# Rework of the adaLN row prefetch in the FFN phases: issuing queue, buffer rotation and step spacing

A Trainium2 kernel in Tile, reviewed for correctness before it was run.

## The reference

~~~python
import math
import jax, jax.numpy as jnp
from jax import lax
import numpy as np
D_MODEL = 1024
BATCH = 1
SEQ = 512
DEPTH = 2
CHUNK = 64
Q_BLOCK = 128
N_A_LAYERS = DEPTH // 2
N_B_LAYERS = DEPTH - N_A_LAYERS
SSM_GROUP = 16
SSM_GROUPS = D_MODEL // SSM_GROUP
SSM_STATE = 64
DT_MIN = 0.001
DT_MAX = 0.1
N_HEADS = 16
QK_NOPE_DIM = 64
QK_ROPE_DIM = 32
V_HEAD_DIM = 64
Q_LORA_RANK = 256
KV_LORA_RANK = 256
ROPE_THETA = 10000.0
ATTN_SCALE = 1.0 / math.sqrt(QK_NOPE_DIM + QK_ROPE_DIM)
D_FF = ((8 * D_MODEL + 3 * 256 - 1) // (3 * 256)) * 256
EPS = 1e-6
kernel_name = "yoco_s5_mla_adaln_encoder"
def rms_norm(x, g):
    xf = x.astype(jnp.float32)
    y = xf * lax.rsqrt(jnp.mean(xf * xf, axis=-1, keepdims=True) + EPS)
    return (y * g.astype(jnp.float32)).astype(x.dtype)
def modulate(h, shift, scale):
    return h * (1.0 + scale[:, None, :]) + shift[:, None, :]
def rope_cos_sin(positions):
    inv = 1.0 / (ROPE_THETA ** (jnp.arange(0, QK_ROPE_DIM, 2, dtype=jnp.float32) / QK_ROPE_DIM))
    ang = positions.astype(jnp.float32)[..., None] * inv
    return jnp.cos(ang), jnp.sin(ang)
def apply_rope(x, cos, sin):
    shape = cos.shape[:2] + (1,) * (x.ndim - 3) + cos.shape[-1:]
    cos = cos.reshape(shape)
    sin = sin.reshape(shape)
    x1, x2 = jnp.split(x.astype(jnp.float32), 2, axis=-1)
    return jnp.concatenate([x1 * cos - x2 * sin, x1 * sin + x2 * cos], axis=-1).astype(x.dtype)
def _complex_linear_combine(e1, e2):
    a1r, a1i, b1r, b1i = e1
    a2r, a2i, b2r, b2i = e2
    ar = a1r * a2r - a1i * a2i
    ai = a1r * a2i + a1i * a2r
    br = a2r * b1r - a2i * b1i + b2r
    bi = a2r * b1i + a2i * b1r + b2i
    return (ar, ai, br, bi)
def s5_mixer(h, lam_re, lam_im, log_dt, b_re, b_im, c_re, c_im, d_skip, w_glu, b_glu):
    bsz, s_len, d = h.shape
    f32 = jnp.float32
    lr = lam_re.astype(f32)
    li = lam_im.astype(f32)
    dt = jnp.exp(log_dt.astype(f32))[:, None]
    mag = jnp.exp(lr * dt)
    ab_re = mag * jnp.cos(li * dt)
    ab_im = mag * jnp.sin(li * dt)
    den = lr * lr + li * li
    nr = ab_re - 1.0
    ni = ab_im
    f_re = (nr * lr + ni * li) / den
    f_im = (ni * lr - nr * li) / den
    br = b_re.astype(f32)
    bi = b_im.astype(f32)
    bb_re = f_re[..., None] * br - f_im[..., None] * bi
    bb_im = f_re[..., None] * bi + f_im[..., None] * br
    cr = c_re.astype(f32)
    ci = c_im.astype(f32)
    n_chunks = s_len // CHUNK
    u = h.astype(f32).reshape(bsz, n_chunks, CHUNK, SSM_GROUPS, SSM_GROUP).transpose(1, 0, 2, 3, 4)
    def chunk_step(carry, u_c):
        s_re, s_im = carry
        bu_re = jnp.einsum('blgp,gnp->blgn', u_c, bb_re)
        bu_im = jnp.einsum('blgp,gnp->blgn', u_c, bb_im)
        a_re = jnp.broadcast_to(ab_re, bu_re.shape)
        a_im = jnp.broadcast_to(ab_im, bu_im.shape)
        pa_re, pa_im, loc_re, loc_im = lax.associative_scan(
            _complex_linear_combine, (a_re, a_im, bu_re, bu_im), axis=1)
        st_re = loc_re + pa_re * s_re[:, None] - pa_im * s_im[:, None]
        st_im = loc_im + pa_re * s_im[:, None] + pa_im * s_re[:, None]
        y = jnp.einsum('blgn,gpn->blgp', st_re, cr) - jnp.einsum('blgn,gpn->blgp', st_im, ci)
        return (st_re[:, -1], st_im[:, -1]), y
    init = (jnp.zeros((bsz, SSM_GROUPS, SSM_STATE), f32), jnp.zeros((bsz, SSM_GROUPS, SSM_STATE), f32))
    _, y = lax.scan(chunk_step, init, u)
    y = y.transpose(1, 0, 2, 3, 4).reshape(bsz, s_len, d)
    y = (y + d_skip.astype(f32) * h.astype(f32)).astype(h.dtype)
    g = jax.nn.gelu(y)
    return g * jax.nn.sigmoid(g @ w_glu + b_glu)
def shared_mla_kv(hk, cos, sin, w_kv_a, kv_a_norm_g, w_kv_b, k_nope_norm_g, k_rope_norm_g):
    bsz, s_len, _ = hk.shape
    kv_a = hk @ w_kv_a
    c_kv, k_rope = jnp.split(kv_a, [KV_LORA_RANK], axis=-1)
    c_kv = rms_norm(c_kv, kv_a_norm_g)
    kv = (c_kv @ w_kv_b).reshape(bsz, s_len, N_HEADS, QK_NOPE_DIM + V_HEAD_DIM)
    k_nope, v = jnp.split(kv, [QK_NOPE_DIM], axis=-1)
    k_nope = rms_norm(k_nope, k_nope_norm_g)
    k_rope = apply_rope(rms_norm(k_rope, k_rope_norm_g), cos, sin)
    return k_nope, k_rope, v
def mla_attention(h, cos, sin, k_nope, k_rope, v, w_dq, q_norm_g, w_uq, q_nope_norm_g, q_rope_norm_g, w_o):
    bsz, s_len, _ = h.shape
    q = rms_norm(h @ w_dq, q_norm_g) @ w_uq
    q = q.reshape(bsz, s_len, N_HEADS, QK_NOPE_DIM + QK_ROPE_DIM)
    q_nope, q_rope = jnp.split(q, [QK_NOPE_DIM], axis=-1)
    q_nope = rms_norm(q_nope, q_nope_norm_g)
    q_rope = apply_rope(rms_norm(q_rope, q_rope_norm_g), cos, sin)
    n_blocks = s_len // Q_BLOCK
    qn_b = q_nope.reshape(bsz, n_blocks, Q_BLOCK, N_HEADS, QK_NOPE_DIM).transpose(1, 0, 2, 3, 4)
    qr_b = q_rope.reshape(bsz, n_blocks, Q_BLOCK, N_HEADS, QK_ROPE_DIM).transpose(1, 0, 2, 3, 4)
    key_chunk = jnp.arange(s_len) // CHUNK
    def block_attn(args):
        qn, qr, blk = args
        s = (jnp.einsum('bqhd,bkhd->bhqk', qn, k_nope, preferred_element_type=jnp.float32)
             + jnp.einsum('bqhr,bkr->bhqk', qr, k_rope, preferred_element_type=jnp.float32)) * ATTN_SCALE
        q_chunk = (blk * Q_BLOCK + jnp.arange(Q_BLOCK)) // CHUNK
        mask = q_chunk[:, None] >= key_chunk[None, :]
        s = jnp.where(mask[None, None], s, -1e30)
        p = jax.nn.softmax(s, axis=-1)
        return jnp.einsum('bhqk,bkhd->bqhd', p.astype(v.dtype), v)
    o = lax.map(block_attn, (qn_b, qr_b, jnp.arange(n_blocks)))
    o = o.transpose(1, 0, 2, 3, 4).reshape(bsz, s_len, N_HEADS * V_HEAD_DIM)
    return o @ w_o
def swiglu(h, w_gate, w_up, w_down):
    return (jax.nn.silu(h @ w_gate) * (h @ w_up)) @ w_down
def setup_inputs(seed: int = 0) -> dict:
    key = jax.random.key(seed)
    ks = iter(jax.random.split(key, 48))
    f32 = jnp.float32
    D, F, G, N, P = D_MODEL, D_FF, SSM_GROUPS, SSM_STATE, SSM_GROUP
    NA, NB = N_A_LAYERS, N_B_LAYERS
    def nrm(shape, scale):
        return jax.random.normal(next(ks), shape, f32) * scale
    def gain(shape):
        return 1.0 + 0.02 * jax.random.normal(next(ks), shape, f32)
    x = jax.random.normal(next(ks), (BATCH, SEQ, D), f32)
    c = jax.random.normal(next(ks), (BATCH, D), f32)
    offsets = jax.random.randint(next(ks), (BATCH, 1), 0, 4096, dtype=jnp.int32)
    positions = offsets + jnp.arange(SEQ, dtype=jnp.int32)[None, :]
    n_idx = jnp.arange(N, dtype=f32)
    inputs = {
        "x": x, "c": c, "positions": positions,
        "ada_w": nrm((DEPTH, D, 6 * D), 0.5 * D ** -0.5),
        "ada_b": nrm((DEPTH, 6 * D), 0.02),
        "norm1_g": gain((DEPTH, D)),
        "norm2_g": gain((DEPTH, D)),
        "ffn_w_gate": nrm((DEPTH, D, F), D ** -0.5),
        "ffn_w_up": nrm((DEPTH, D, F), D ** -0.5),
        "ffn_w_down": nrm((DEPTH, F, D), F ** -0.5),
        "s5_lam_re": -0.5 + 0.01 * jax.random.normal(next(ks), (NA, G, N), f32),
        "s5_lam_im": math.pi * n_idx[None, None, :] + 0.01 * jax.random.normal(next(ks), (NA, G, N), f32),
        "s5_log_dt": jax.random.uniform(next(ks), (NA, G), f32, math.log(DT_MIN), math.log(DT_MAX)),
        "s5_b_re": nrm((NA, G, N, P), P ** -0.5),
        "s5_b_im": nrm((NA, G, N, P), P ** -0.5),
        "s5_c_re": nrm((NA, G, P, N), N ** -0.5),
        "s5_c_im": nrm((NA, G, P, N), N ** -0.5),
        "s5_d": nrm((NA, D), 1.0),
        "s5_w_glu": nrm((NA, D, D), D ** -0.5),
        "s5_b_glu": nrm((NA, D), 0.02),
        "kv_ada_w": nrm((D, 2 * D), 0.5 * D ** -0.5),
        "kv_ada_b": nrm((2 * D,), 0.02),
        "kv_norm_g": gain((D,)),
        "w_kv_a": nrm((D, KV_LORA_RANK + QK_ROPE_DIM), D ** -0.5),
        "kv_a_norm_g": gain((KV_LORA_RANK,)),
        "w_kv_b": nrm((KV_LORA_RANK, N_HEADS * (QK_NOPE_DIM + V_HEAD_DIM)), KV_LORA_RANK ** -0.5),
        "k_nope_norm_g": gain((QK_NOPE_DIM,)),
        "k_rope_norm_g": gain((QK_ROPE_DIM,)),
        "mla_w_dq": nrm((NB, D, Q_LORA_RANK), D ** -0.5),
        "mla_q_norm_g": gain((NB, Q_LORA_RANK)),
        "mla_w_uq": nrm((NB, Q_LORA_RANK, N_HEADS * (QK_NOPE_DIM + QK_ROPE_DIM)), Q_LORA_RANK ** -0.5),
        "mla_q_nope_norm_g": gain((NB, QK_NOPE_DIM)),
        "mla_q_rope_norm_g": gain((NB, QK_ROPE_DIM)),
        "mla_w_o": nrm((NB, N_HEADS * V_HEAD_DIM, D), (N_HEADS * V_HEAD_DIM) ** -0.5),
    }
    return inputs
def reference(x, c, positions, ada_w, ada_b, norm1_g, norm2_g, ffn_w_gate, ffn_w_up, ffn_w_down,
              s5_lam_re, s5_lam_im, s5_log_dt, s5_b_re, s5_b_im, s5_c_re, s5_c_im, s5_d, s5_w_glu, s5_b_glu,
              kv_ada_w, kv_ada_b, kv_norm_g, w_kv_a, kv_a_norm_g, w_kv_b, k_nope_norm_g, k_rope_norm_g,
              mla_w_dq, mla_q_norm_g, mla_w_uq, mla_q_nope_norm_g, mla_q_rope_norm_g, mla_w_o):
    cos, sin = rope_cos_sin(positions)
    c_act = jax.nn.silu(c)
    k_nope = k_rope = v = None
    for l in range(DEPTH):
        shift1, scale1, gate1, shift2, scale2, gate2 = jnp.split(c_act @ ada_w[l] + ada_b[l], 6, axis=-1)
        if l == N_A_LAYERS:
            k_shift, k_scale = jnp.split(c_act @ kv_ada_w + kv_ada_b, 2, axis=-1)
            hk = modulate(rms_norm(x, kv_norm_g), k_shift, k_scale)
            k_nope, k_rope, v = shared_mla_kv(hk, cos, sin, w_kv_a, kv_a_norm_g, w_kv_b,
                                              k_nope_norm_g, k_rope_norm_g)
        h = modulate(rms_norm(x, norm1_g[l]), shift1, scale1)
        if l < N_A_LAYERS:
            mix = s5_mixer(h, s5_lam_re[l], s5_lam_im[l], s5_log_dt[l], s5_b_re[l], s5_b_im[l],
                           s5_c_re[l], s5_c_im[l], s5_d[l], s5_w_glu[l], s5_b_glu[l])
        else:
            j = l - N_A_LAYERS
            mix = mla_attention(h, cos, sin, k_nope, k_rope, v, mla_w_dq[j], mla_q_norm_g[j], mla_w_uq[j],
                                mla_q_nope_norm_g[j], mla_q_rope_norm_g[j], mla_w_o[j])
        x = x + gate1[:, None, :] * mix
        h = modulate(rms_norm(x, norm2_g[l]), shift2, scale2)
        x = x + gate2[:, None, :] * swiglu(h, ffn_w_gate[l], ffn_w_up[l], ffn_w_down[l])
    return x
_drawn_inputs = setup_inputs
def setup_inputs(seed=0):
    import zlib
    import numpy as np
    out = dict(_drawn_inputs(seed))
    spreads = {}
    factors = {'norm1_g': 8.0,
     'norm2_g': 6.417,
     's5_lam_re': 200.0,
     's5_lam_im': 3.351,
     's5_log_dt': 3.891,
     's5_b_re': 4.957,
     's5_b_im': 4.801,
     's5_c_re': 4.854,
     's5_c_im': 4.933,
     's5_b_glu': 8.0,
     'kv_ada_b': 8.0,
     'kv_norm_g': 8.0,
     'kv_a_norm_g': 8.0,
     'k_nope_norm_g': 8.0,
     'k_rope_norm_g': 8.0,
     'mla_q_norm_g': 8.0,
     'mla_q_nope_norm_g': 22.721,
     'mla_q_rope_norm_g': 22.112}
    for name, (base, spread) in spreads.items():
        noise = np.random.default_rng([zlib.crc32(name.encode()), seed]).standard_normal(out[name].shape)
        drawn = base * np.exp(spread * noise) if base else spread * noise
        out[name] = __import__('jax').numpy.asarray(drawn.astype(out[name].dtype))
    for name, factor in factors.items():
        out[name] = (out[name] * factor).astype(out[name].dtype)
    return out
~~~

## The kernel before

This version passed the check below.

Parts that the change does not touch are left out, as marked.

~~~python
import heapq
import itertools
from contextlib import ExitStack
import numpy as np
import concourse.bass as bass
import concourse.tile as tile
from concourse import mybir
from concourse.masks import make_identity
F32 = mybir.dt.float32
F32R = mybir.dt.float32r
I32 = mybir.dt.int32
AF = mybir.ActivationFunctionType
ALU = mybir.AluOpType
AX = mybir.AxisListType
P = 128
D = 1024
S = 512
F = 2816
KT = D // P
FT = F // P
H = 16
NOPE = 64
ROPE = 32
VD = 64
QK = NOPE + ROPE
EPS = 1e-6
SCALE = float(np.float32(1.0 / np.sqrt(QK)))
MAGIC = 12582912.0
NEG = -1e30
SIN_C = [1.0, -1.66666666e-01, 8.33333188e-03, -1.98409588e-04, 2.75255616e-06, -2.38893151e-08]
COS_C = [1.0, -0.5, 4.16666651e-02, -1.38888676e-03, 2.47998825e-05, -2.71811842e-07]
EXP_C = [1.0, 0.5, 1.66666667e-01, 4.16666667e-02, 8.33333333e-03, 1.38888889e-03, 1.98412698e-04]
ARENA = 128
# ... lines 34 to 41 left out
class Trunk:
    def __init__(self, ctx, tc, io, out, dbg=None):
# ... lines 44 to 49 left out
        self.low = self.nc.vector
        self.clock, self.due, self.order = 0.0, [], itertools.count()
        self.const = ctx.enter_context(tc.tile_pool(name="const", bufs=1))
        self.ring = ctx.enter_context(tc.tile_pool(name="ring", bufs=3))
        self.tmp = ctx.enter_context(tc.tile_pool(name="tmp", bufs=2))
        self.psum = None
        self.banks(ps=2, pb=2, tb=3, ac=1)
        self.xT = self.const.tile([P, KT, S], F32, tag="xT", name="xT")
# ... lines 58 to 61 left out
    def banks(self, **split):
# ... lines 63 to 65 left out
        self.psum = self.tc.tile_pool(name=self.name("psum"), bufs=1, space=bass.MemoryType.PSUM, reuse_waits="tile")
# ... lines 67 to 76 left out
    def ps(self, tag="ps"):
        return self.psum_.tile([P, 512], F32, tag=tag, name=self.name(tag), bufs=self.split_[tag])
    def at(self, kb, shape, dt=F32):
# ... lines 80 to 84 left out
        return self.placed[key]
    def tiles(self, kb, n, dt=F32R):
        return [self.at(kb + 2 * k, [P, S], dt) for k in range(n)]
    def tick(self, us):
        self.clock += us
        while self.due and self.due[0][0] <= self.clock:
            heapq.heappop(self.due)[2]()
    def later(self, us, fn):
        heapq.heappush(self.due, (self.clock + us, next(self.order), fn))
    def chain(self, steps):
        left = list(steps)
        def go():
            left.pop(0)[1]()
            if left:
                self.later(left[0][0], go)
        self.later(left[0][0], go)
        return left
    def settle(self, left, n=0):
# ... lines 103 to 108 left out
    def cst(self, shape, dt=F32, name="c"):
        nm = self.name(name)
        return self.const.tile(shape, dt, tag=nm, name=nm)
    def dump(self, key, ap):
        if key in self.dbg:
            self.nc.sync.dma_start(out=self.dbg[key], in_=ap)
    def mul(self, eng, out, a, b):
        return eng.tensor_tensor(out=out, in0=a, in1=b, op=ALU.mult)
# ... lines 117 to 125 left out
    def expm1(self, pool, x, n, want_exp=True):
        v = self.nc.vector
        it = iter(range(9))
        t = lambda dt=F32: pool.tile([P, n], dt, tag=f"e{next(it)}", name=self.name("e"))
# ... lines 130 to 143 left out
    def sincos(self, pool, ang, n):
        v = self.nc.vector
        it = iter(range(9))
        t = lambda: pool.tile([P, n], F32, tag=f"sc{next(it)}", name=self.name("t"))
# ... lines 148 to 163 left out
    def rsqrt(self, pool, ss, n, inv_d, tag):
        v = self.nc.vector
        var = pool.tile([P, n], F32, tag=tag + "v", name=self.name("var"))
        sh = pool.tile([P, n], I32, tag=tag + "s", name=self.name("sh"))
        y = pool.tile([P, n], I32, tag=tag + "y", name=self.name("y"))
        t = pool.tile([P, n], F32, tag=tag + "t", name=self.name("t"))
# ... lines 170 to 200 left out
    def vectors(self, pool):
        nc, io = self.nc, self.io
        rows = pool.tile([P, P], F32, tag="rows_a", name="rows_a")
        at = 0
        for key, n in (("norm1_g", 16), ("norm2_g", 16), ("kv_norm_g", 8), ("s5_b_glu", 8), ("kv_a_norm_g", 2), ("mla_q_norm_g", 2)):
            ap = io[key]
            src = ap.rearrange("(r p) -> r p", p=P) if len(ap.shape) == 1 else ap.rearrange("l (r p) -> (l r) p", p=P)
            nc.scalar.dma_start(out=rows[at:at + n], in_=src)
            at += n
        rows_b = pool.tile([P, P], F32, tag="rows_b", name="rows_b")
# ... lines 211 to 222 left out
    def ada_rows(self, jobs, place):
        nc, v = self.nc, self.nc.vector
        tiles, self.put_off = {}, []
        def load(n, k):
            src, col0, _ = jobs[n]
            tiles[n, k] = place(n, k)
            nc.sync.dma_start(out=tiles[n, k], in_=src[k * P:(k + 1) * P, col0:col0 + 1024])
        def pair(n, i):
            if i == 0:
                self.rows_acc = self.ps("ac")
            ks = (2 * i, 2 * i + 1)
            ws = [tiles.pop((n, k)) for k in ks]
            last = None
            for j in (3, 2, 1, 0):
# ... lines 237 to 239 left out
        def close(at):
            row = self.tmp.tile([P, 512], F32, tag="t1", name=self.name("adrow"))
# ... lines 242 to 248 left out
                return
            col = self.cst([P, 8], name="adcol")
            nc.scalar.copy(out=col, in_=pt)
            self.put_off.append(lambda: v.tensor_tensor(out=cols(self.mod), in0=col.rearrange("a (m h) -> a m h", h=2),
                                                        in1=cols(self.adab), op=ALU.add))
        steps = []
        for n, (_, _, at) in enumerate(jobs):
            steps += [lambda n=n, i=i: pair(n, i) for i in range(4)]
            steps.append(lambda at=at: close(at))
        return load, steps
    def ada_jobs(self, jobs, w, new, ahead=3):
        nc, v = self.nc, self.nc.vector
        loads = [(src[k * P:(k + 1) * P, col0:col0 + n * P], n) for src, col0, at, n in jobs for k in range(KT)]
        tiles, ends = [], []
        def load():
            if loads:
                src, n = loads.pop(0)
                tiles.append(w(n))
                nc.sync.dma_start(out=tiles[-1], in_=src)
        def product(at, n, k):
            x = tiles.pop(0)
            if k == 0:
                self.acc_ = new(n)
            acc = self.acc_
            if k == 0:
                v.tensor_scalar(out=acc, in0=x, scalar1=self.csil[:, 0:1], scalar2=None, op0=ALU.mult)
            else:
                v.scalar_tensor_tensor(out=acc, in0=x, scalar=self.csil[:, k:k + 1], in1=acc, op0=ALU.mult, op1=ALU.add)
            load()
            if k == KT - 1:
                for a in range(0, n, 4):
                    t = self.tmp.tile([P, 16, 32], F32, tag="t1", name=self.name("at"))
                    v.transpose(out=t.rearrange("a b c -> a (b c)"), in_=acc[:, a * P:(a + 4) * P])
                    if not ends:
                        self.part_ = self.const.tile([P, 8, 4], F32, tag="part", name=self.name("part"), bufs=2)
                    o = at + a - (ends[0] if ends else at)
                    v.tensor_reduce(out=self.part_[:, o:o + 4].rearrange("a m b -> a (m b)"), in_=t, axis=AX.X, op=ALU.add)
                    ends.append(at + a)
                if len(ends) == 2:
                    self.later(3.0, flush)
        def flush():
            if not ends:
                return
            lo, n = ends[0], 4 * len(ends)
            ends.clear()
            pt = self.ps("st")[:, 0:n]
            with self.tc.issue_after(self.last_mm):
# ... lines 296 to 298 left out
        for _ in range(ahead):
            yield load
        for _, _, at, n in jobs:
            for k in range(KT):
                yield lambda at=at, n=n, k=k: product(at, n, k)
        yield flush
    def turned(self, x, half, t, u):
        g = self.nc.gpsimd
        both = lambda a: a.unsqueeze(1).to_broadcast([P, 2, 32])
        self.mul(g, t, x, x)
        self.add(g, u, t[:, 0], t[:, 1])
        self.mul(g, u, u, half)
        self.sub(g, u, half, u)
        self.mul(g, t, x, both(u))
        self.add(g, x, x, t)
# ... lines 314 to 325 left out
    def s5(self, ada):
# ... lines 327 to 329 left out
        with ExitStack() as es:
            sp = es.enter_context(tc.tile_pool(name="s5c", bufs=1))
            early = Scratch(self, W0 + 24)
            wait = lambda ins: tc.issue_after(ins.ins)
            t32 = lambda nm: early.tile([P, 32], F32, tag=nm)
            lam = early.tile([96, P], F32, tag="lam", name="lam")
            nc.sync.dma_start(out=lam[0:32].rearrange("a (b n) -> a b n", b=2),
                              in_=io["s5_lam_re"].rearrange("o (b a) n -> a (o b) n", b=2))
            nc.sync.dma_start(out=lam[32:64].rearrange("a (b n) -> a b n", b=2),
                              in_=io["s5_lam_im"].rearrange("o (b a) n -> a (o b) n", b=2))
            ldt = sp.tile([96, 2], F32, tag="ldt", name="ldt")
            nc.sync.dma_start(out=ldt[64:96], in_=io["s5_log_dt"].rearrange("o (b a) -> a (o b)", b=2))
            braw = self.at(U0, [32, 2, 2, 1024])
            nc.sync.dma_start(out=braw[:, 0], in_=io["s5_b_re"].rearrange("o (b a) n p -> a (o b) (n p)", b=2))
            nc.sync.dma_start(out=braw[:, 1], in_=io["s5_b_im"].rearrange("o (b a) n p -> a (o b) (n p)", b=2))
            craw = self.at(V0, [P, 2, 2, 4, 64])
            for i, key in enumerate(("s5_c_re", "s5_c_im")):
                nc.sync.dma_start(out=craw[:, i], in_=io[key].rearrange("o (b t a) p n -> (o a p) b t n", b=2, t=4))
            xj = self.at(X0, [P, 8, 512])
            xv = io["x"].rearrange("o (c j) (h f) -> h (o c) j f", j=8, h=2)
            for h in range(2):
                nc.sync.dma_start(out=xj[h * 64:(h + 1) * 64], in_=xv[h])
            def place(n, k):
                if k % 4 < 3 and (n > 1 or k < 4):
                    return self.ring.tile([P, 1024], F32, tag="raw", name=self.name("adaw"), bufs=3)
                if k % 4 == 3 and (n > 1 or k < 4):
                    return sp.tile([P, 1024], F32, tag="adaw", name=self.name("adaw"))
                return self.at(V0 + 28 if k == 7 else V0 + 12 + 4 * (k - 4), [P, 1024])
            parts = len(ada)
            load, ada = self.ada_rows(ada, place)
            loads = iter([(n, k) for n in range(parts) for k in range(KT)])
            fetch = lambda n=1: [load(*x) for x in itertools.islice(loads, n)]
            ada = iter(ada)
            count = itertools.count()
            def step(n=1):
                for f in itertools.islice(ada, n):
                    f()
                    part, i = divmod(next(count), 5)
                    if i < 4 and not (part == 1 and i > 1):
                        fetch(2)
# ... lines 370 to 374 left out
            lt = early.tile([P, 96], F32, tag="lt", name="lt")
# ... lines 376 to 403 left out
            pw = sp.tile([P, 9, 2, 32], F32, tag="pw", name="pw")
            pw_r, pw_i = pw[:, :, 0], pw[:, :, 1]
            pw_s, pw_d = (sp.tile([P, 9, 32], F32, tag=n, name=n) for n in ("pw_s", "pw_d"))
# ... lines 407 to 424 left out
            pt = lambda n: [early.tile([P, 4, 2, 32], F32, tag=n + i) for i in "12"]
# ... lines 426 to 448 left out
            sel = sp.tile([P, 2, 2], F32, tag="sel", name="sel")
# ... lines 450 to 454 left out
            r8 = sp.tile([P, 32], F32, tag="r8", name="r8")
# ... lines 456 to 458 left out
            rr = [sp.tile([P, 8, 64], F32, tag=f"rr{i}", name=f"rr{i}") for i in range(2)]
            half = t32("half")
            g.memset(half, 0.5)
            for t in rr:
                g.memset(t[:, :, 0:1], 0.0)
            one, far = (sp.tile([P, 9, 2, 32], F32, tag=n, name=n) for n in ("one", "far"))
            early.kb = V0 + 24
            tmp2, gt = [early.tile([P, 2, 32], F32, tag=n) for n in ("g1", "g2")], pt("gt")
            x = one[:, 1]
            a = early.tile([P, 2, 32], F32, tag="cs")
            g.tensor_copy(out=a[:, 0], in_=cs)
            g.tensor_copy(out=a[:, 1], in_=sn)
            for _ in range(3):
# ... lines 472 to 475 left out
                a = x
            self.turned(x, half, tmp2[0], tmp2[1][:, 0])
            self.powers(g, one, gt)
            (one_c, one_s), (far_c, far_s) = ([t[:, :, i] for i in range(2)] for t in (one, far))
            tn = lambda n: sp.tile([P, 9, 32], F32, tag=n, name=n)
# ... lines 481 to 493 left out
            turns = [[sp.tile([P, 8, 64], F32, tag=t, name=t) for t in ("tc", "ts")],
                     *([self.at(X0 + kb + 2 * i, [P, 8, 64]) for i in range(2)] for kb in (8, 4))]
            def tables(q):
# ... lines 497 to 502 left out
                k1, k2 = (self.tmp.tile([P, 8, 64], F32, tag="t0", name=self.name("k")) for _ in range(2))
# ... lines 504 to 517 left out
            ss = early.tile([P, 8], F32, tag="ss", name="ss")
            for r in range(8):
                junk = self.tmp.tile([P, 512], F32, tag="t1", name=self.name("junk"))
                nc.scalar.activation(out=junk, in_=xj[:, r], func=AF.Square, accum_out=ss[:, r:r + 1])
            pair = early.tile([P, P], F32, tag="pair", name="pair")
# ... lines 523 to 534 left out
            drow = early.tile([8, 4, 2, 16], F32, tag="drow", name="drow")
# ... lines 536 to 539 left out
            eye = early.tile([P, 16], F32, tag="eye", name="eye")
            v.tensor_reduce(out=eye, in_=self.ident.rearrange("k (a p) -> k p a", p=16), axis=AX.X, op=ALU.add)
            dsk = sp.tile([P, 8, 16], F32, tag="dsk", name="dsk")
# ... lines 543 to 545 left out
            dp = es.enter_context(tc.tile_pool(name="s5d", bufs=1, space=bass.MemoryType.DRAM))
            kk = [self.at(X0 + 2 * i, [P, 2, 15, 16]) for i in range(2)]
            tt = [sp.tile([P, 8, 2, 8, 16], F32, tag="tt", name="tt")] + [self.at(W0 + 8 * q, [P, 8, 2, 8, 16]) for q in range(1, 4)]
            def kernels(q):
# ... lines 550 to 561 left out
                kd = dp.tile([8, 2, 16, 15, 16], F32, tag=f"kd{q}", name=f"kd{q}")
# ... lines 563 to 570 left out
            for q in range(8):
# ... lines 572 to 581 left out
                for i in range(2):
# ... lines 583 to 586 left out
                    copied = nc.scalar.copy(out=ww[q // 2][:, i, here].rearrange("a g n -> a (g n)"), in_=pq)
                with wait(done), tc.issue_after(mapped):
                    if q in (0, 2, 3, 4, 5, 6):
                        step()
                with wait(copied):
                    nc.scalar.activation(out=xn[:, :, 7 - q], in_=xj[:, q].rearrange("a (g p) -> a g p", p=16), func=AF.Copy,
                                         scale=rs[:, q:q + 1])
                with wait(done), wait(copied):
                    residual(q // 2, q % 2)
            with wait(turn):
# ... lines 597 to 599 left out
            mc = sp.tile([P, 2, 8], F32, tag="mc", name="mc")
# ... lines 601 to 606 left out
            sgu = sp.tile([P, 2, 32, 2], F32, tag="sgu", name="sgu")
# ... lines 608 to 637 left out
            def turned(q, back):
                z_r, z_i = (t.rearrange("a (g c) -> a g c", c=64) for t in zs[q])
                tc_, ts_ = turns[q % 3]
                m = [self.tmp.tile([P, 8, 64], F32, tag="t1", name=self.name("m")) for _ in range(2)]
# ... lines 642 to 761 left out
            do(inter, 7)
            assert next(ada, None) is None
            self.dump("u", u)
            self.dump("gel", gel)
    def wsplit(self, shape, src, dst=None):
        nc = self.nc
        raw = self.ring.tile(shape, F32, tag="raw", name=self.name("raw"), bufs=3)
        wh, wl = dst or [self.wring.tile(shape, F32R, tag=t, name=self.name(t)) for t in ("wh", "wl")]
        self.last_raw = nc.sync.dma_start(out=raw, in_=src).ins
        flat = lambda t: t.rearrange("a k m -> a (k m)")
        nc.scalar.copy(out=flat(wh), in_=flat(raw))
# ... lines 773 to 776 left out
    def mm3(self, out, lhs, rhs, start, stop):
# ... lines 778 to 781 left out
        self.tick(3 * max(0.107, rhs[0].shape[-1] * 0.000422))
    def split(self, hi, lo, src):
        self.nc.scalar.copy(out=hi, in_=src)
        self.nc.vector.tensor_tensor(out=lo, in0=src, in1=hi.bitcast(F32), op=ALU.subtract)
    def product(self, out, blocks, act, sl):
        at, n = 0, sum(b[0].shape[1] for b in blocks)
# ... lines 788 to 792 left out
    HALVES = (slice(0, 256), slice(256, 512))
    ALL = slice(0, 512)
    def square(self, m, sl):
        nc = self.nc
        n = sl.stop - sl.start
        if m == 0:
            if sl.start == 0:
                self.sums = self.tmp.tile([P, S], F32, tag="sums", name=self.name("sums"), bufs=1)
            nc.scalar.activation(out=self.sums[:, sl], in_=self.xT[:, m, sl], func=AF.Square)
            return
        sq = self.tmp.tile([P, n], F32, tag="t1", name=self.name("sq"))
        nc.scalar.activation(out=sq, in_=self.xT[:, m, sl], func=AF.Square)
        self.add(nc.vector, self.sums[:, sl], self.sums[:, sl], sq)
    def norm(self, sl, parts):
# ... lines 807 to 810 left out
        def rms():
# ... lines 812 to 817 left out
            st["diag"] = self.tmp.tile([P, n, P], F32, tag="diag", name=self.name("diag"), bufs=1)
            for t in range(n):
                nc.vector.tensor_scalar(out=st["diag"][:, t], in0=self.ident, scalar1=r[:, t:t + 1], scalar2=None, op0=ALU.mult)
        def spread():
            st["rb"] = st["ps"][:, 0:w]
            nc.tensor.matmul(st["rb"], lhsT=self.ones, rhs=st["diag"].rearrange("a t p -> a (t p)"), start=True, stop=True)
        return self.chain([(1.7, rms), (3.1, spread)] + [(0.3 if i == 0 else 0.68, lambda f=f: f(st["rb"])) for i, f in enumerate(parts)])
    def gain(self, g, scale):
        t = self.cst([P, 8], name="sg")
        self.nc.vector.scalar_tensor_tensor(out=t, in0=scale, scalar=1.0, in1=g, op0=ALU.add, op1=ALU.mult)
        return t
    def modulate(self, sg, shift, hi, lo, sl):
        nc, v = self.nc, self.nc.vector
        def part(k, rb):
            t = self.tmp.tile([P, sl.stop - sl.start], F32, tag="t0", name=self.name("xs"))
            v.scalar_tensor_tensor(out=t, in0=self.xT[:, k, sl], scalar=sg[:, k:k + 1], in1=rb, op0=ALU.mult, op1=ALU.mult)
            nc.scalar.activation(out=hi[k][:, sl], in_=t, func=AF.Identity, bias=shift[:, k:k + 1])
            self.last_mod = v.scalar_tensor_tensor(out=lo[k][:, sl], in0=t, scalar=shift[:, k:k + 1], in1=hi[k][:, sl].bitcast(F32),
                                                   op0=ALU.add, op1=ALU.subtract).ins
        return [lambda rb, k=k: part(k, rb) for k in range(KT)]
    def residual(self, m, src, gate, sl):
        self.nc.vector.scalar_tensor_tensor(out=self.xT[:, m, sl], in0=src, scalar=gate[:, m:m + 1], in1=self.xT[:, m, sl],
                                            op0=ALU.mult, op1=ALU.add)
    def outputs(self, blocks, act, done, tail, between):
        for m in range(KT - tail):
            pt = self.ps()
            self.product(pt, blocks(m), act, self.ALL)
            done(m, pt, self.ALL)
        last = [(m, self.ps()) for m in range(KT - tail, KT)]
        for h, sl in enumerate(self.HALVES):
            for m, pt in last:
                self.product(pt[:, sl], blocks(m), act, sl)
                done(m, pt[:, sl], sl)
            between(h)
    def spread_out(self, steps, start, every, gate):
        steps = iter(steps)
        def one():
            step = next(steps, None)
            if step:
                with ExitStack() as es:
# ... lines 858 to 861 left out
        def more():
            if one():
                self.later(every, more)
        def rest():
            while one():
                pass
        self.later(start, more)
        return rest
    def glu(self, between):
        nc = self.nc
        hi, lo = self.tiles(0, KT), self.tiles(16, KT)
        order = [0, 4, 1, 5, 2, 6, 3, 7]
        with self.tc.issue_after(self.s5_last.ins):
# ... lines 875 to 877 left out
        def done(m, pt, sl):
            t = self.tmp.tile([P, sl.stop - sl.start], F32, tag="t0", name=self.name("sg"))
# ... lines 880 to 882 left out
            self.square(m, sl)
        def blocks(m):
            dst = [self.at(32 + 8 * m + 4 * i, [P, KT, P], F32R) for i in range(2)] if m < 2 else None
            return [self.wblock(self.io["s5_w_glu"][0], 0, KT, m * P, P, dst)]
        self.outputs(blocks, lambda k: (hi[k], lo[k]), done, 6, between)
    PLACES = ((48, 64, 0, 80), (0, 16, 32, 76))
    def ffn_in(self, l):
        o = l * 48
        hi, lo = (self.tiles(kb, KT) for kb in self.PLACES[l][0:2])
        sg = []
        def part(h):
            if not sg:
                sg.append(self.gain(self.n2g[:, l * 8:(l + 1) * 8], self.mod[:, o + 32:o + 40]))
            sl = self.HALVES[h]
            self.norms[h] = self.norm(sl, self.modulate(sg[0], self.mod[:, o + 24:o + 32], hi, lo, sl))
        return part
    def spare(self, l, i):
        return [self.at((32, 104)[l] + 8 * i + 4 * j, [P, KT, P], F32R) for j in range(2)]
    def ffn(self, l, done, between, extra=()):
        nc, io = self.nc, self.io
        hi, lo, ah, al = (self.tiles(kb, n) for kb, n in zip(self.PLACES[l], (KT, KT, FT, FT)))
        act = lambda k: (hi[k], lo[k])
        rest = self.spread_out(extra, 34.0, 1.8, lambda: (self.last_raw, self.last_mod))
        def after(h):
            if h == 0:
                rest()
            between(h)
        first = range(3)
        for ms in [first] + [(m,) for m in range(len(first), FT)]:
            m0 = ms[0]
            bl = [[self.wblock(io[w][l], 0, KT, m * P, P, self.spare(l, i) if m == 2 else None)
                   for i, w in enumerate(("ffn_w_gate", "ffn_w_up"))] for m in ms]
            pp = [[self.ps(), self.ps()] for m in ms]
            for h, sl in enumerate(self.HALVES if m0 == 0 else (self.ALL,)):
                if m0 == 0:
                    self.settle(self.norms[h])
                for i in range(len(ms)):
                    for b, pt in zip(bl[i], pp[i]):
                        self.product(pt[:, sl], [b], act, sl)
            for i, m in enumerate(ms):
                t = self.tmp.tile([P, S], F32, tag="t0", name=self.name("si"))
# ... lines 924 to 928 left out
        def fin(m, pt, sl):
            self.residual(m, pt, gate, sl)
            done(m, sl)
        self.outputs(blocks, lambda k: (ah[k], al[k]), fin, 2 if l else 3, after)
    def emit_out(self, m, sl):
        self.later(1.5, lambda: self.emit(m, sl))
    def emit(self, m, sl):
        nc = self.nc
# ... lines 937 to 942 left out
        o = self.tmp.tile([P, w // P, P], F32, tag="t1", name=self.name("o"))
        nc.scalar.copy(out=o.rearrange("a t p -> a (t p)"), in_=pt[:, 0:w])
        nc.sync.dma_start(out=self.out[0, sl, m * P:(m + 1) * P].rearrange("(t p) f -> p t f", p=P), in_=o)
    def rope_tables(self, pool):
        nc, io, v = self.nc, self.io, self.nc.vector
        pi = pool.tile([4, P], I32, tag="pi", name="pi")
        nc.sync.dma_start(out=pi, in_=io["positions"].rearrange("o (t p) -> (o t) p", p=P))
        rows = pool.tile([4, P], F32, tag="rows", name="rows")
        v.tensor_copy(out=rows, in_=pi)
        pt = self.ps("st")
        self.transpose(pt[:, 0:4], rows, self.ident[0:4, 0:4])
        pf = pool.tile([P, 4], F32, tag="pf", name="pf")
        v.tensor_copy(out=pf, in_=pt[:, 0:4])
        inv = (np.float32(1.0) / (np.float32(10000.0) ** (np.arange(0, ROPE, 2, dtype=np.float32) / np.float32(ROPE)))).astype(np.float32)
        it = pool.tile([P, 16], F32, tag="inv", name="inv")
        for j in range(16):
            v.memset(it[:, j:j + 1], float(inv[j]))
        ang = pool.tile([P, 4, 16], F32, tag="rang", name="rang")
# ... lines 961 to 963 left out
    def rope_gains(self, pool, g, cs):
        gb = pool.tile([P, ROPE], F32, tag=self.name("rg"), name=self.name("rg"))
        self.nc.sync.dma_start(out=gb, in_=g.partition_broadcast(P))
        out = []
        for i, j in ((0, 0), (1, 1), (1, 0), (0, 1)):
# ... lines 969 to 972 left out
    def rotate(self, eng, tabs, x, y, nh, ts=slice(0, 4)):
# ... lines 974 to 977 left out
        ro = self.tmp.tile([P, 2, *n[1:]], F32, tag="sums", name=self.name("ro"), bufs=1)
        t1, t2 = ro[:, 0], ro[:, 1]
        for y_, p, q, op in ((y1, a, b, self.sub), (y2, c, e, self.add)):
            self.mul(eng, t1, x1, p)
            self.mul(eng, t2, x2, q)
            op(eng, y_, t1, t2)
    def mla_setup(self):
        nc, io, v = self.nc, self.io, self.nc.vector
        pool = Scratch(self, 120)
# ... lines 987 to 990 left out
        for t, key in ((self.gk, io["k_nope_norm_g"]), (self.gq, io["mla_q_nope_norm_g"][0])):
            v.memset(t, 1.0)
            nc.sync.dma_start(out=t[0:NOPE], in_=key.unsqueeze(1))
        v.tensor_scalar(out=self.gq, in0=self.gq, scalar1=-SCALE, scalar2=None, op0=ALU.mult)
    OT = [(64 + 4 * i, 66 + 4 * i) for i in range(4)] + [(120, 122), (124, 126), (80, 82), (84, 86)]
    def mla_in(self):
        nc, io, v = self.nc, self.io, self.nc.vector
        sm = self.sm = self.ctx.enter_context(self.tc.tile_pool(name="mla_s", bufs=1))
        xh, xl = self.tiles(48, KT), self.tiles(64, KT)
        self.ckvT = [self.at(80 + 4 * i, [P, 2, S], F32R) for i in range(2)]
        self.qaT = [self.at(88 + 4 * i, [P, 2, S], F32R) for i in range(2)]
        raws = (self.at(32, [P, 4, 288]), self.at(37, [P, 4, 256]))
        bias = (self.at(41, [P, 288]), self.at(42.125, [P, 256]))
        self.krope = sm.tile([P, 4, 1, ROPE], F32, tag="krope", name="krope")
        ss = sm.tile([P, 3, 4], F32, tag="ss_l", name="ss_l")
        sgs, ws, r1 = [], {}, {}
        def tile_done(m, sl):
            self.square(m, sl)
            self.split(xh[m][:, sl], xl[m][:, sl], self.xT[:, m, sl])
        def weights(i):
            src, width = ((io["w_kv_a"], 288), (io["mla_w_dq"][0], 256))[i]
            shift = self.mod[:, (96, 48)[i]:]
            acc = self.tmp.tile([P, width], F32, tag="t0", name=self.name("acc"))
            ws[i] = []
            for k0, n, dst in (((0, 3, None), (3, 3, None), (6, 2, None)), ((0, 3, [self.at(kb, [P, 3, 256], F32R) for kb in (44, 124)]),
                                                                            (3, 3, None), (6, 2, None)))[i]:
                raw = self.ring.tile([P, n, width], F32, tag="raw", name=self.name("raw"), bufs=3)
                wh, wl = dst or [self.wring.tile([P, n, width], F32R, tag=t, name=self.name(t)) for t in ("wh", "wl")]
                nc.sync.dma_start(out=raw, in_=src[k0 * P:(k0 + n) * P].rearrange("(k p) m -> p k m", p=P))
                for j in range(n):
                    k = k0 + j
# ... lines 1022 to 1024 left out
                    if k == 0:
                        v.tensor_scalar(out=acc, in0=raw[:, j], scalar1=shift[:, 0:1], scalar2=None, op0=ALU.mult)
                    else:
                        v.scalar_tensor_tensor(out=acc, in0=raw[:, j], scalar=shift[:, k:k + 1], in1=acc, op0=ALU.mult, op1=ALU.add)
                    ws[i].append((wh[:, j], wl[:, j]))
            return acc
        def add_up(i, acc):
            width = acc.shape[1]
            pt = self.ps("st")[:, 0:width]
            nc.tensor.matmul(pt, lhsT=self.ones, rhs=acc, start=True, stop=True)
            nc.scalar.copy(out=bias[i], in_=pt)
        def rms(h):
# ... lines 1037 to 1048 left out
        def normed(i, t, pt):
            raw = raws[i][:, t]
            v.scalar_tensor_tensor(out=raw, in0=pt, scalar=r1[t // 2][:, t % 2:t % 2 + 1], in1=bias[i], op0=ALU.mult, op1=ALU.add)
            junk = self.tmp.tile([P, 288], F32, tag="t1", name=self.name("junk"))
# ... lines 1053 to 1055 left out
        def turn(i, h):
# ... lines 1057 to 1061 left out
            for f in range(2):
                hi = dst[0][:, f, h * 256:(h + 1) * 256]
                src = pt[:, f * 256:(f + 1) * 256]
                nc.scalar.activation(out=hi, in_=src, func=AF.Copy, scale=g[:, f:f + 1])
                v.scalar_tensor_tensor(out=dst[1][:, f, h * 256:(h + 1) * 256], in0=src, scalar=g[:, f:f + 1], in1=hi.bitcast(F32),
                                       op0=ALU.mult, op1=ALU.subtract)
        def half(h):
            if not h:
                sgs.extend((self.gain(self.kvg, self.mod[:, 104:112]), self.gain(self.n1g[:, 8:16], self.mod[:, 56:64])))
                self.later(1.7, lambda: rms(0))
            else:
                accs[1] = weights(1)
                accs[0] = weights(0)
        accs = {}
        def latents():
            self.eps = [sm.tile([P, 4], F32, tag=t, name=t) for t in ("eps_k", "eps_q")]
# ... lines 1078 to 1102 left out
        self.latents = latents
        return tile_done, half
    def mla(self, done, between):
        nc, io = self.nc, self.io
# ... lines 1107 to 1122 left out
        lat = self.latents()
        next(lat)
        self.banks(ps=6, po=2)
        self.project(0, [self.at(kb, [P, 2, 512], F32R) for kb in (0, 8)], [self.at(kb, [P, 2, 384], F32R) for kb in (16, 24)])
        rot = self.tmp.tile([P, 4, 4, ROPE], F32, tag="t0", name=self.name("rot"))
        for h in range(2):
            for t in (2 * h, 2 * h + 1):
                self.project_q(0, t)
            self.rotate_q(rot, slice(2 * h, 2 * h + 2))
        next(lat)
        nc.scalar.copy(out=self.ktm[:, :, :, NOPE:QK], in_=self.krope.to_broadcast([P, 4, 4, ROPE]))
        self.last = self.norm_q(nc.vector, rot)
        rest = [self.project_k(0, t, (self.normed, self.at(44 + t, [P, 4, NOPE]))) for t in range(4)]
        for i in rest[0:2]:
            i()
        self.norm_k(nc.vector)
        with self.tc.issue_after(self.normed):
            for i in rest[2:4]:
                i()
        warm = self.sm.tile([P, 4], F32, tag="warm", name="warm")
# ... lines 1143 to 1167 left out
        def fin(m, pt, sl):
            self.residual(m, pt, gate, sl)
            done(m, sl)
        self.banks(ps=6, st=2)
        self.outputs(lambda m: [self.wblock(io["mla_w_o"][0], 0, KT, m * P)], lambda k: (oT[0][k], oT[1][k]), fin, 6, between)
    def fill(self, q, h):
        g = self.nc.gpsimd
        if q > 3:
            return
        if h == 0:
# ... lines 1178 to 1181 left out
            rot = self.tmp.tile([P, 4, 4, ROPE], F32, tag="t0", name=self.name("rot"))
# ... lines 1183 to 1191 left out
    def project(self, q, kv=None, uq=None):
# ... lines 1193 to 1197 left out
        self.hss = self.sm.tile([P, 3, 4, 4], F32, tag="hss", name=self.name("hss"), bufs=2)
    def after(self, ins):
        return self.tc.issue_after(ins) if ins else ExitStack()
    def project_k(self, q, t, first=None):
# ... lines 1202 to 1207 left out
        behind, sk = first or (None, self.tmp.tile([P, 4, NOPE], F32, tag="t1", name=self.name("sk")))
# ... lines 1209 to 1212 left out
        vh, vl = (x[:, t].rearrange("a r (s c) -> a r s c", c=64)[:, :, 0:3:2] for x in self.vals[q % 2])
        src = pk.rearrange("a (r s c) -> a r s c", r=2, s=2)[:, :, :, NOPE:P]
        r = self.rk[:, t:t + 1]
        nc.scalar.activation(out=vh, in_=src, func=AF.Copy, scale=r)
        def rest():
            for i in range(2):
                v.scalar_tensor_tensor(out=vl[:, i], in0=src[:, i], scalar=r, in1=vh[:, i].bitcast(F32), op0=ALU.mult, op1=ALU.subtract)
        return rest if first else rest()
    def project_q(self, q, t):
        nc, v = self.nc, self.nc.vector
# ... lines 1223 to 1226 left out
        sq = self.tmp.tile([P, 4, QK], F32, tag="t1", name=self.name("sq"))
# ... lines 1228 to 1251 left out
    def turn(self, h, i, behind=None):
        nc, v = self.nc, self.nc.vector
        src, g = ((self.ktm, self.gk), (self.qtm, self.gq))[i]
        pt = self.ps()
        for t in range(4):
            self.transpose(pt[0:QK, t * P:(t + 1) * P], src[:, t, h], self.ident)
        hi, lo = self.heads[h][i]
        self.last_turn = nc.scalar.activation(out=hi[0:QK], in_=pt[0:QK], func=AF.Copy, scale=g)
        with self.after(behind):
            v.scalar_tensor_tensor(out=lo, in0=pt[0:QK], scalar=g, in1=hi[0:QK].bitcast(F32), op0=ALU.mult, op1=ALU.subtract)
    OFF = (0, 128, 384, 768)
    def scores(self, h, n):
# ... lines 1264 to 1266 left out
        mn, su = (self.sm.tile([P, 4], F32, tag=t, name=self.name(t), bufs=3) for t in ("mn", "su"))
# ... lines 1268 to 1280 left out
    def scale(self, p, su):
        rc = self.sm.tile([P, 4], F32, tag="rc", name=self.name("rc"), bufs=3)
# ... lines 1283 to 1290 left out
    PIECES = ((0,), (1,), (2, 3))
# ... lines 1292 to 1312 left out
                         hh == 0 and k == 0, hh == 1 and k == 3)
                a += w
        if hh:
            self.split(oT[0][n // 2], oT[1][n // 2], po)
    def run(self):
        io, v, g = self.io, self.nc.vector, self.nc.gpsimd
        self.setup()
        a0, a1, kv = io["ada_w"][0], io["ada_w"][1], io["kv_ada_w"]
        first = [(a0, at * P, at) for at in (0, 8, 16, 24, 32)]
        halves = lambda src, col, at, n: [(src, (col + 4 * i) * P, at + 4 * i, 4) for i in range(n)]
        later = halves(a0, 40, 40, 2) + halves(kv, 0, 96, 4) + halves(a1, 0, 48, 10)
        self.s5(first)
        self.banks(ps=6, st=2)
        self.wring = self.ctx.enter_context(self.tc.tile_pool(name="wring", bufs=4, reuse_waits="tile"))
        self.glu(self.ffn_in(0))
        self.dump("x1", self.xT)
        mla_part = []
        tile_done, half = self.mla_in()
        buf, acc = itertools.cycle((124, 126)), itertools.cycle((44, 46))
        jobs = self.ada_jobs(later, lambda n: self.at(next(buf), [P, n * P]), lambda n: self.at(next(acc), [P, n * P]), 2)
        self.ffn(0, tile_done, half, itertools.chain([self.mla_setup], jobs))
        self.dump("x2", self.xT)
        self.mla(self.square, self.ffn_in(1))
        self.dump("x3", self.xT)
        buf, acc = itertools.cycle((120, 122)), itertools.cycle((124, 126))
        jobs = self.ada_jobs(halves(a1, 40, 88, 2), lambda n: self.at(next(buf), [P, n * P]), lambda n: self.at(next(acc), [P, n * P]), 2)
        self.ffn(1, self.emit_out, lambda h: None, jobs)
        self.tick(2.0)
        self.psum.__exit__(None, None, None)
_INS = ["x", "c", "positions", "ada_w", "ada_b", "norm1_g", "norm2_g", "ffn_w_gate", "ffn_w_up", "ffn_w_down",
        "s5_lam_re", "s5_lam_im", "s5_log_dt", "s5_b_re", "s5_b_im", "s5_c_re", "s5_c_im", "s5_d", "s5_w_glu", "s5_b_glu",
        "kv_ada_w", "kv_ada_b", "kv_norm_g", "w_kv_a", "kv_a_norm_g", "w_kv_b", "k_nope_norm_g", "k_rope_norm_g",
        "mla_w_dq", "mla_q_norm_g", "mla_w_uq", "mla_q_nope_norm_g", "mla_q_rope_norm_g", "mla_w_o"]
def kernel(**inputs):
    import concourse.bacc as bacc
    from concourse.bass_utils import run_bass_kernel_spmd
    nc = bacc.Bacc("TRN2", target_bir_lowering=False, num_devices=1)
    arrays, io = {}, {}
    for name in _INS:
        a = np.ascontiguousarray(inputs[name])
        arrays[f"in_{name}"] = a
        io[name] = nc.dram_tensor(f"in_{name}", a.shape, mybir.dt.from_np(a.dtype), kind="ExternalInput").ap()
    out = nc.dram_tensor("out_x", (1, S, D), F32, kind="ExternalOutput").ap()
    with tile.TileContext(nc, schedule_with_timeline_sim=True) as tc:
# ... lines 1357 to 1361 left out
~~~

## The change

The modulation-vector jobs that run in the background of the two feed-forward phases should fetch their weight rows further ahead and stay out of the way of the FFN weight stream. Their loads move from the sync queue to the scalar queue and are issued at the head of each product rather than at its end. They rotate through three row buffers instead of two, and the room comes from folding the two accumulators into one. The spacing of the background steps becomes a parameter of `ffn`, set to 1.9 for the first layer.

~~~diff
--- before.py
+++ after.py
@@ -263,19 +263,19 @@
         def load():
             if loads:
                 src, n = loads.pop(0)
                 tiles.append(w(n))
-                nc.sync.dma_start(out=tiles[-1], in_=src)
+                nc.scalar.dma_start(out=tiles[-1], in_=src)
         def product(at, n, k):
+            load()
             x = tiles.pop(0)
             if k == 0:
                 self.acc_ = new(n)
             acc = self.acc_
             if k == 0:
                 v.tensor_scalar(out=acc, in0=x, scalar1=self.csil[:, 0:1], scalar2=None, op0=ALU.mult)
             else:
                 v.scalar_tensor_tensor(out=acc, in0=x, scalar=self.csil[:, k:k + 1], in1=acc, op0=ALU.mult, op1=ALU.add)
-            load()
             if k == KT - 1:
                 for a in range(0, n, 4):
                     t = self.tmp.tile([P, 16, 32], F32, tag="t1", name=self.name("at"))
                     v.transpose(out=t.rearrange("a b c -> a (b c)"), in_=acc[:, a * P:(a + 4) * P])
@@ -897,13 +897,13 @@
             self.norms[h] = self.norm(sl, self.modulate(sg[0], self.mod[:, o + 24:o + 32], hi, lo, sl))
         return part
     def spare(self, l, i):
         return [self.at((32, 104)[l] + 8 * i + 4 * j, [P, KT, P], F32R) for j in range(2)]
-    def ffn(self, l, done, between, extra=()):
+    def ffn(self, l, done, between, extra=(), start=34.0, every=1.8):
         nc, io = self.nc, self.io
         hi, lo, ah, al = (self.tiles(kb, n) for kb, n in zip(self.PLACES[l], (KT, KT, FT, FT)))
         act = lambda k: (hi[k], lo[k])
-        rest = self.spread_out(extra, 34.0, 1.8, lambda: (self.last_raw, self.last_mod))
+        rest = self.spread_out(extra, start, every, lambda: (self.last_raw, self.last_mod))
         def after(h):
             if h == 0:
                 rest()
             between(h)
@@ -1327,16 +1327,16 @@
         self.glu(self.ffn_in(0))
         self.dump("x1", self.xT)
         mla_part = []
         tile_done, half = self.mla_in()
-        buf, acc = itertools.cycle((124, 126)), itertools.cycle((44, 46))
-        jobs = self.ada_jobs(later, lambda n: self.at(next(buf), [P, n * P]), lambda n: self.at(next(acc), [P, n * P]), 2)
-        self.ffn(0, tile_done, half, itertools.chain([self.mla_setup], jobs))
+        buf = itertools.cycle((124, 126, 46))
+        jobs = self.ada_jobs(later, lambda n: self.at(next(buf), [P, n * P]), lambda n: self.at(44, [P, n * P]), 2)
+        self.ffn(0, tile_done, half, itertools.chain([self.mla_setup], jobs), 34.0, 1.9)
         self.dump("x2", self.xT)
         self.mla(self.square, self.ffn_in(1))
         self.dump("x3", self.xT)
-        buf, acc = itertools.cycle((120, 122)), itertools.cycle((124, 126))
-        jobs = self.ada_jobs(halves(a1, 40, 88, 2), lambda n: self.at(next(buf), [P, n * P]), lambda n: self.at(next(acc), [P, n * P]), 2)
+        buf = itertools.cycle((120, 122, 124))
+        jobs = self.ada_jobs(halves(a1, 40, 88, 2), lambda n: self.at(next(buf), [P, n * P]), lambda n: self.at(126, [P, n * P]), 2)
         self.ffn(1, self.emit_out, lambda h: None, jobs)
         self.tick(2.0)
         self.psum.__exit__(None, None, None)
 _INS = ["x", "c", "positions", "ada_w", "ada_b", "norm1_g", "norm2_g", "ffn_w_gate", "ffn_w_up", "ffn_w_down",
~~~

## The check

The check is the build for the chip, then a run in the instruction-level simulator with its race detector on. The run must end, and the outputs must be finite and agree with the reference within bounds. The ways it can end:

A. it passes
B. a data race: two accesses to the same memory (SBUF, PSUM or DRAM) that nothing orders, a PSUM bank conflict among them
C. a semaphore race: a wait that different increments can meet, or an increment or clear that is not ordered with a wait and can change what the wait sees
D. deadlock or hang: instructions wait on each other for ever, whether the build finds the cycle, the simulator stops, or the run times out
E. NaN or inf turns up in an output or on the way
F. wrong values: finite, but they differ from the reference by more than the check allows
G. a read of memory that was never written or still holds another tile's data, or an access out of bounds
H. the build refuses the kernel: no space, an operand or instruction that the hardware rules do not allow, or a check of the builder such as low-precision accumulation
I. the chip stops the program with an error

## The review, before the run

**Row buffers (least trusted place).** `ahead` is 2, so rows 0 and 1 are loaded before product 0. Product i now calls `load()` first, which fetches row i+2, and then pops row i. With `itertools.cycle((124, 126, 46))`, row i+2 goes into slot (i+2)%3 = (i-1)%3. That slot was last read by product i-1, which is already traced. Rows i and i+1 occupy the other two slots, so at most three rows are live in three slots. With only two buffers the early load would overwrite row i before its read, but both call sites have three. When `loads` is empty, `load()` does nothing and the last two pops still find their rows. The buffer's write-after-read is DMA against Vector, and Tile records it through the arena view, as it did before.

**Single accumulator.** `new` returns 44 (126 in the second FFN) for every job. The old acc is read last by `v.transpose` in the k = 7 product. The next write is the k = 0 `tensor_scalar` on the same engine, later in program order. `flush` reads `part_`, not acc, so the delayed flush does not see the overwrite.

**Arena overlap, FFN 0.** `ah` takes 0–44 and `al` takes 80–124. `hi` and `lo` take 48–80. Each row of 512 floats is 2 KB, so the jobs use 44–48 and 124–128, the same bytes as before. The new early write is the DMA to 46, during product 0. `spare(0, 1)` covers 40–48 and holds weights for m = 2. Those products are all traced after 3·2·8·0.648 = 31.1 µs. Steps begin at 34 µs with `mla_setup`, then two loads, so product 0 comes near 40 µs. The old code already wrote acc 44, inside the same 44–48 weight tile, at that point. `weights(1)` reuses 44 and 124 only in `half(1)`, after `rest()`.

**Arena overlap, FFN 1.** `al` ends at 120 and `spare(1, ·)` covers 104–120. Rows use 120, 122 and 124, and acc uses 126. The `oT` tiles at 120–128 are last read by the `mla_w_o` products, which are traced before this FFN.

**Step count.** FFN 0 has 1 + 2 + 16·8 + 1 = 132 steps. A full-width tick is 0.648 µs, so both 1.8 and 1.9 round up to three ticks, 1.945 µs. Six half-width ticks give the same figure. The last step falls near 34 + 131·1.945 = 289 µs. The gate and up products take 228 µs, five down blocks 71 µs and the first half of the tail 21 µs, so `rest()` comes near 321 µs. It therefore does not run many jobs without ticks. That would matter because a third entry in `ends` would run past the eight columns of `part_`. Each job takes 15.6 µs, so the flush 3 µs after every second job fires in time, and `part` with two slots suffices.

**Consumers of `mod`.** Columns 40–48 are produced first and are used from the down projection on. Columns 48–88 and 96–112 are used in `half` or later, after `rest()`. FFN 1 needs about 20 steps, long before `fin` reads the gate at 88–96.

**Queue change.** `issue_after(self.last_raw)` constrains only sync instructions, so the scalar loads lose that pin and may be scheduled earlier. The pin is an ordering hint without a semaphore. The sources are kernel inputs, and the destination hazards are tracked as data dependencies. A scalar DMA may wait for Vector at the head of its queue, but a schedule that respects the dependencies forms no cycle. The loads take no pool slots, so slot order for `t1`, `part` and `st` is unchanged. `vectors` already uses `nc.scalar.dma_start`.

**Numerics and shapes.** The products, their order over k and all dtypes are unchanged. Each load fills the whole [128, 512] view before its read.

The remaining doubt is a different timeline schedule on the scalar engine, or a hazard in the arena code not shown.

Chances: A 0.90, B 0.03, C 0.01, D 0.02, E 0.005, F 0.015, G 0.01, H 0.005, I 0.005.

Forecast: A

## The result

The version passed the check.

## An earlier try

An earlier version of this change read memory that it had not written, or went out of bounds:

~~~text
RuntimeError: Attempt to read data for sbuf tensor a40_305_1935 (id: 225) accessed memory that's potentially conflicting with
  - a40_495_2837 (line 83, 
~~~

From that version to this one:

~~~diff
--- before.py
+++ after.py
@@ -892,23 +892,23 @@
         sg = []
         def part(h):
             if not sg:
                 sg.append(self.gain(self.n2g[:, l * 8:(l + 1) * 8], self.mod[:, o + 32:o + 40]))
             sl = self.HALVES[h]
             self.norms[h] = self.norm(sl, self.modulate(sg[0], self.mod[:, o + 24:o + 32], hi, lo, sl))
         return part
     def spare(self, l, i):
         return [self.at((32, 104)[l] + 8 * i + 4 * j, [P, KT, P], F32R) for j in range(2)]
-    def ffn(self, l, done, between, extra=(), start=10.0, every=1.55):
+    def ffn(self, l, done, between, extra=(), start=34.0, every=1.8):
         nc, io = self.nc, self.io
         hi, lo, ah, al = (self.tiles(kb, n) for kb, n in zip(self.PLACES[l], (KT, KT, FT, FT)))
         act = lambda k: (hi[k], lo[k])
-        rest = self.spread_out(extra, start, every, lambda: (self.last_mod,))
+        rest = self.spread_out(extra, start, every, lambda: (self.last_raw, self.last_mod))
         def after(h):
             if h == 0:
                 rest()
             between(h)
         first = range(3)
         for ms in [first] + [(m,) for m in range(len(first), FT)]:
             m0 = ms[0]
             bl = [[self.wblock(io[w][l], 0, KT, m * P, P, self.spare(l, i) if m == 2 else None)
                    for i, w in enumerate(("ffn_w_gate", "ffn_w_up"))] for m in ms]
@@ -1322,27 +1322,27 @@
         halves = lambda src, col, at, n: [(src, (col + 4 * i) * P, at + 4 * i, 4) for i in range(n)]
         later = halves(a0, 40, 40, 2) + halves(kv, 0, 96, 4) + halves(a1, 0, 48, 10)
         self.s5(first)
         self.banks(ps=6, st=2)
         self.wring = self.ctx.enter_context(self.tc.tile_pool(name="wring", bufs=4, reuse_waits="tile"))
         self.glu(self.ffn_in(0))
         self.dump("x1", self.xT)
         mla_part = []
         tile_done, half = self.mla_in()
-        buf, acc = itertools.cycle((124, 126, 40, 42, 120, 122)), itertools.cycle((44, 46))
-        jobs = self.ada_jobs(later, lambda n: self.at(next(buf), [P, n * P]), lambda n: self.at(next(acc), [P, n * P]), 5)
-        self.ffn(0, tile_done, half, itertools.chain([self.mla_setup], jobs))
+        buf = itertools.cycle((124, 126, 46))
+        jobs = self.ada_jobs(later, lambda n: self.at(next(buf), [P, n * P]), lambda n: self.at(44, [P, n * P]), 2)
+        self.ffn(0, tile_done, half, itertools.chain([self.mla_setup], jobs), 34.0, 1.9)
         self.dump("x2", self.xT)
         self.mla(self.square, self.ffn_in(1))
         self.dump("x3", self.xT)
         buf = itertools.cycle((120, 122, 124))
         jobs = self.ada_jobs(halves(a1, 40, 88, 2), lambda n: self.at(next(buf), [P, n * P]), lambda n: self.at(126, [P, n * P]), 2)
-        self.ffn(1, self.emit_out, lambda h: None, jobs, 34.0, 5.0)
+        self.ffn(1, self.emit_out, lambda h: None, jobs)
         self.tick(2.0)
         self.psum.__exit__(None, None, None)
 _INS = ["x", "c", "positions", "ada_w", "ada_b", "norm1_g", "norm2_g", "ffn_w_gate", "ffn_w_up", "ffn_w_down",
         "s5_lam_re", "s5_lam_im", "s5_log_dt", "s5_b_re", "s5_b_im", "s5_c_re", "s5_c_im", "s5_d", "s5_w_glu", "s5_b_glu",
         "kv_ada_w", "kv_ada_b", "kv_norm_g", "w_kv_a", "kv_a_norm_g", "w_kv_b", "k_nope_norm_g", "k_rope_norm_g",
         "mla_w_dq", "mla_q_norm_g", "mla_w_uq", "mla_q_nope_norm_g", "mla_q_rope_norm_g", "mla_w_o"]
 def kernel(**inputs):
     import concourse.bacc as bacc
     from concourse.bass_utils import run_bass_kernel_spmd
~~~

## Which parts matter

Each of these was run through the same check:

- the change without its part at lines 267 to 269 (from `nc.sync.dma_start(out=tiles[-1], in_=src)`) of the kernel before: was refused by the build ("IndexError: pop from empty list /   line 862, in more: if one(): /   line 859, in one: step()")
- the change without its part at lines 277 to 277 (from `load()`) of the kernel before: gave wrong values ("output 0 (1, 512, 1024): relative error 1.406e+00 (under 2e-2 is asked for); farthest at (0, 205, 1001): -82.79483795166016 for 90.13014221191406")

## Why

**Load per product.** `product` calls `load()` once, at its head, before `x = tiles.pop(0)`. Two `yield load` steps come first, so rows 0 to i+2 have been requested when product i reads row i. Row i+2 goes to slot (i+2)%3, which product i-1 last read. Three slots, `(124, 126, 46)` or `(120, 122, 124)`, exactly hold the live rows i, i+1 and i+2.

Both runs with a part left out confirm this count.

- Without lines 267 to 269, the load at the head is missing and the one at the tail has been removed. Only the two `ahead` loads exist, products 0 and 1 pop them, and product 2 finds the list empty. The build stopped with "IndexError: pop from empty list".
- Without the removal at line 277, each product loads twice. Product 0 requests row 2 into 46, reads row 0 from 124, then requests row 3 into 124, which is free by then. Product 1 requests row 4 into 126 while row 1 still waits there, and then reads 126. The run ended with "relative error 1.406e+00".

That second slip gave wrong numbers and no refused read. A likely reason is `return self.placed[key]`: the same offset, shape and dtype return the same tile. The overwrite is then an ordinary ordered reuse of one tile, so the dependencies were respected and only the data was wrong. Lines 80 to 84 are left out, so this remains an inference.

**Arena bytes.** Rows and accumulator use 44–48 and 124–128 KB in the first FFN, outside `ah` (0–44) and `al` (80–124). The FFN weight tiles that share some of these bytes are `spare(0, 1)`, two 4 KB tiles over 40–48. `mla_setup`, the step before the loads, also has `Scratch(self, 120)`, whose extent is not printed. The products that read it are traced by 48 × 0.648 = 31.1 µs, and the steps start at 34.

The earlier try used slots `(124, 126, 40, 42, 120, 122)` with five loads ahead and `start=10.0`. Its first steps run every five half-width ticks, 1.62 µs, so the loads begin near 12 µs and the one into 40 comes near 15 µs. A load into 40 is then traced before the second-half m = 2 `ffn_w_up` products read their weights there. The simulator refused a read of `a40_305_1935`, in conflict with `a40_495_2837`.

Offset 40 is also `ah[20]`, which later row loads would overwrite as well. The printed part of the message names two tiles at that offset but not their uses, so it does not say which of the two collided first. The next version removed both possible causes at once: the slots left `ah` and `al`, and the start went back to 34.0.

**Single accumulator.** In program order, `v.transpose` reads acc in the k = 7 product, and the next job's k = 0 `tensor_scalar` then overwrites it, also on Vector. Tile sees both accesses on one tile. The delayed `flush` takes `part_`, not acc. No run isolates this part.

**Queue.** The loads are now on `nc.scalar`, so the gate's `self.last_raw`, a sync instruction, no longer holds them back. Arena dependencies still order them, and the pass agrees. This version with `nc.sync` and the head load kept was not run, so the effect of the queue alone is unknown.

**Step spacing.** 1.8 and 1.9 both round up to three ticks of 0.648 µs, about 1.94 µs, so in full-width stretches the new argument gives the same spacing. The 132 steps end near 289 µs, before `rest()` at about 321. Other spacings in this version were not run.

## On a chip

No chip run is shown, so the simulator pass leaves the order of real DMA completions open. The Trainium skill's "DMA: Bandwidth & Descriptors" page says that completion is not FIFO per issuing engine and that loads in flight should not share a semaphore. Up to three row loads may now be pending on the scalar queue, and how the generated semaphores are assigned is not shown.

## The review in hindsight

The forecast was right. The deciding step was the slot count: "That slot was last read by product i-1, which is already traced." The same arithmetic predicts both runs with a part left out: no load leaves nothing to pop, and two loads per product reach row 4 in slot 126 before row 1 is read.

The arena paragraph was the other step that counted. It placed the end of the m = 2 weight reads at 31.1 µs and the first step at 34 µs, and kept the rows outside `ah` and `al`. Those are the two conditions that the earlier try broke with `start=10.0` and with slots 40, 42, 120 and 122.

No real flaw shows. Two things stayed unsaid. The arena list leaves out `Scratch(self, 120)` of `mla_setup`, which is traced before the row loads. And a slot reused too early need not raise a memory error: the doubled load was caught by the comparison with the reference. In reading the code, the row count is the guard against that.

## What to carry to other kernels

When a prefetch moves ahead of the read it feeds, recount the slots: rows requested before the read of row i, minus the rows already read, must fit the rotation, and the loads issued per step should match the rows read per step until the list runs out. A miscount within one rotation can give wrong values with no memory error, as the doubled load did here. When buffers borrow arena space, list every tile over those bytes and compare its last read, in traced order, with the first borrowed write, and the last borrowed read with the next owner's first write. Moving the start earlier or widening the rotation needs that list again.
